# SSD decay path: running sums broadcast through a DRAM scratch instead of a selector matmul, decay arithmetic moved later in the attention phase, and part of the hidden-state split moved to GpSimd

A Trainium2 kernel in Tile, reviewed for correctness before it was run.

## The reference

~~~python
import math
import jax, jax.numpy as jnp
from jax import lax
import numpy as np
D_MODEL = 1024
BATCH = 1
SEQ = 1024
DEPTH = 1
N_META = 16
BLOCK = 128
N_PAD = BLOCK - N_META
SB_HEADS = 8
SB_HEAD_DIM = 64
SB_WIDTH = SB_HEADS * SB_HEAD_DIM
SSM_HEADS = 16
SSM_HEAD_DIM = 64
SSM_WIDTH = SSM_HEADS * SSM_HEAD_DIM
SSM_GROUPS = 2
SSM_STATE = 128
CONV_K = 4
CONV_CH = SSM_WIDTH + 2 * SSM_GROUPS * SSM_STATE
MLA_HEADS = 8
Q_LORA = 384
KV_LORA = 256
QK_NOPE = 64
QK_ROPE = 32
V_HEAD = 64
MLA_WIDTH = MLA_HEADS * V_HEAD
ROPE_BASE = 10000.0
MIX_WIDTH = SB_WIDTH + SSM_WIDTH + MLA_WIDTH
D_FF = -(-8 * D_MODEL // (3 * 256)) * 256
IN_SPLITS = (SB_WIDTH, SB_WIDTH, SB_WIDTH, SSM_WIDTH, CONV_CH, SSM_HEADS, Q_LORA, KV_LORA, QK_ROPE)
IN_DIM = 3 * SB_WIDTH + SSM_WIDTH + CONV_CH + SSM_HEADS + Q_LORA + KV_LORA + QK_ROPE
EPS = 1e-6
kernel_name = "hymba_sb_ssd_mla_hybrid"
F32 = jnp.float32
def rmsnorm(x, g):
    xf = x.astype(F32)
    y = xf * lax.rsqrt(jnp.mean(xf * xf, axis=-1, keepdims=True) + EPS)
    return (y * g.astype(F32)).astype(x.dtype)
def rope_tables(length):
    pos = (jnp.arange(length) - N_PAD).astype(F32)
    inv = ROPE_BASE ** (-jnp.arange(0, QK_ROPE, 2, dtype=F32) / QK_ROPE)
    ang = pos[:, None] * inv[None, :]
    return jnp.cos(ang), jnp.sin(ang)
def apply_rope(x, cos, sin):
    xf = x.astype(F32)
    x1, x2 = jnp.split(xf, 2, axis=-1)
    return jnp.concatenate([x1 * cos - x2 * sin, x1 * sin + x2 * cos], axis=-1).astype(x.dtype)
def sweep_query_blocks(block_fn, q):
    b, L, h, d = q.shape
    nb = L // BLOCK
    qb = jnp.moveaxis(q.reshape(b, nb, BLOCK, h, d), 1, 0)
    starts = jnp.arange(nb) * BLOCK
    out = lax.map(lambda a: block_fn(a[0], a[1]), (qb, starts))
    return jnp.moveaxis(out, 0, 1).reshape(b, L, h, out.shape[-1])
def stick_breaking_attention(q, k, v, valid):
    L = k.shape[1]
    scale = 1.0 / math.sqrt(SB_HEAD_DIM)
    kidx = jnp.arange(L)
    kf = k.astype(F32)
    vf = v.astype(F32)
    def block(qb, start):
        qidx = start + jnp.arange(BLOCK)
        mask = (kidx[None, :] < qidx[:, None]) & valid[None, :]
        z = jnp.einsum('bqhd,bkhd->bhqk', qb.astype(F32), kf) * scale
        log_1m = jnp.where(mask, jax.nn.log_sigmoid(-z), 0.0)
        between = lax.cumsum(log_1m, axis=3, reverse=True) - log_1m
        w = jnp.exp(jnp.where(mask, jax.nn.log_sigmoid(z) + between, -jnp.inf))
        return jnp.einsum('bhqk,bkhd->bqhd', w, vf)
    return sweep_query_blocks(block, q).astype(q.dtype)
def mla_attention(q, k, v, valid):
    L = k.shape[1]
    scale = 1.0 / math.sqrt(QK_NOPE + QK_ROPE)
    kidx = jnp.arange(L)
    kf = k.astype(F32)
    vf = v.astype(F32)
    def block(qb, start):
        qidx = start + jnp.arange(BLOCK)
        mask = (kidx[None, :] <= qidx[:, None]) & valid[None, :]
        s = jnp.einsum('bqhd,bkhd->bhqk', qb.astype(F32), kf) * scale
        p = jax.nn.softmax(jnp.where(mask, s, -1e30), axis=-1)
        return jnp.einsum('bhqk,bkhd->bqhd', p, vf)
    return sweep_query_blocks(block, q).astype(q.dtype)
def ssd_chunked(xh, dt, a, bm, cm):
    b, L, H, P = xh.shape
    G, N = bm.shape[2], bm.shape[3]
    J = H // G
    nc = L // BLOCK
    X = (xh * dt[..., None]).reshape(b, nc, BLOCK, G, J, P)
    dA = (dt * a).reshape(b, nc, BLOCK, G, J)
    Acs = jnp.cumsum(dA, axis=2)
    Bc = bm.reshape(b, nc, BLOCK, G, N)
    Cc = cm.reshape(b, nc, BLOCK, G, N)
    tri = jnp.tril(jnp.ones((BLOCK, BLOCK), dtype=bool))
    seg = Acs[:, :, :, None] - Acs[:, :, None, :]
    Ldec = jnp.exp(jnp.where(tri[None, None, :, :, None, None], seg, -jnp.inf))
    CB = jnp.einsum('bclgn,bcsgn->bclsg', Cc, Bc)
    y_diag = jnp.einsum('bclsgj,bcsgjp->bclgjp', CB[..., None] * Ldec, X)
    decay = jnp.exp(Acs[:, :, -1:] - Acs)
    states = jnp.einsum('bclgn,bclgjp->bcgjpn', Bc, X * decay[..., None])
    chunk_decay = jnp.exp(Acs[:, :, -1])
    def step(carry, inp):
        cd, st = inp
        return carry * cd[..., None, None] + st, carry
    init = jnp.zeros((b, G, J, P, N), F32)
    _, prev = lax.scan(step, init, (jnp.moveaxis(chunk_decay, 1, 0), jnp.moveaxis(states, 1, 0)))
    prev = jnp.moveaxis(prev, 0, 1)
    y_off = jnp.einsum('bclgn,bcgjpn->bclgjp', Cc, prev) * jnp.exp(Acs)[..., None]
    return (y_diag + y_off).reshape(b, L, H, P)
def ssd_mixer(z, xbc, dt_raw, conv_w, conv_b, dt_bias, a_log, d_skip, norm_g, valid):
    b, L, _ = xbc.shape
    xbc = xbc * valid[None, :, None].astype(xbc.dtype)
    xbc = lax.conv_general_dilated(
        xbc, conv_w[:, None, :].astype(xbc.dtype), window_strides=(1,), padding=[(CONV_K - 1, 0)],
        dimension_numbers=('NWC', 'WIO', 'NWC'), feature_group_count=CONV_CH) + conv_b.astype(xbc.dtype)
    xbc = jax.nn.silu(xbc)
    xs, bm, cm = jnp.split(xbc, [SSM_WIDTH, SSM_WIDTH + SSM_GROUPS * SSM_STATE], axis=-1)
    xh = xs.reshape(b, L, SSM_HEADS, SSM_HEAD_DIM).astype(F32)
    bm = bm.reshape(b, L, SSM_GROUPS, SSM_STATE).astype(F32)
    cm = cm.reshape(b, L, SSM_GROUPS, SSM_STATE).astype(F32)
    dt = jax.nn.softplus(dt_raw.astype(F32) + dt_bias.astype(F32)) * valid[None, :, None].astype(F32)
    a = -jnp.exp(a_log.astype(F32))
    y = ssd_chunked(xh, dt, a, bm, cm) + xh * d_skip.astype(F32)[:, None]
    y = y.reshape(b, L, SSM_WIDTH)
    return rmsnorm(y * jax.nn.silu(z.astype(F32)), norm_g).astype(z.dtype)
def setup_inputs(seed: int = 0) -> dict:
    key = jax.random.key(seed)
    ks = jax.random.split(key, 24)
    def dense(k, shape, fan_in):
        return jax.random.normal(k, shape, F32) * fan_in ** -0.5
    def gain(k, shape):
        return 1.0 + 0.02 * jax.random.normal(k, shape, F32)
    dt0 = jnp.exp(jax.random.uniform(ks[6], (DEPTH, SSM_HEADS), F32, math.log(1e-3), math.log(1e-1)))
    return {
        "x": jax.random.normal(ks[0], (BATCH, SEQ, D_MODEL), F32),
        "meta_tokens": jax.random.normal(ks[1], (N_META, D_MODEL), F32),
        "mix_norm_g": gain(ks[2], (DEPTH, D_MODEL)),
        "w_in": dense(ks[3], (DEPTH, D_MODEL, IN_DIM), D_MODEL),
        "conv_w": dense(ks[4], (DEPTH, CONV_K, CONV_CH), CONV_K),
        "conv_b": 0.02 * jax.random.normal(ks[5], (DEPTH, CONV_CH), F32),
        "dt_bias": dt0 + jnp.log(-jnp.expm1(-dt0)),
        "a_log": jnp.log(jax.random.uniform(ks[7], (DEPTH, SSM_HEADS), F32, 1.0, 16.0)),
        "d_skip": gain(ks[8], (DEPTH, SSM_HEADS)),
        "ssm_norm_g": gain(ks[9], (DEPTH, SSM_WIDTH)),
        "q_norm_g": gain(ks[10], (DEPTH, Q_LORA)),
        "w_uq": dense(ks[11], (DEPTH, Q_LORA, MLA_HEADS * (QK_NOPE + QK_ROPE)), Q_LORA),
        "kv_norm_g": gain(ks[12], (DEPTH, KV_LORA)),
        "w_ukv": dense(ks[13], (DEPTH, KV_LORA, MLA_HEADS * (QK_NOPE + V_HEAD)), KV_LORA),
        "w_out": dense(ks[14], (DEPTH, MIX_WIDTH, D_MODEL), MIX_WIDTH),
        "ffn_norm_g": gain(ks[15], (DEPTH, D_MODEL)),
        "w_gate": dense(ks[16], (DEPTH, D_MODEL, D_FF), D_MODEL),
        "w_up": dense(ks[17], (DEPTH, D_MODEL, D_FF), D_MODEL),
        "w_down": dense(ks[18], (DEPTH, D_FF, D_MODEL), D_FF),
        "final_norm_g": gain(ks[19], (D_MODEL,)),
    }
def reference(x, meta_tokens, mix_norm_g, w_in, conv_w, conv_b, dt_bias, a_log, d_skip, ssm_norm_g,
              q_norm_g, w_uq, kv_norm_g, w_ukv, w_out, ffn_norm_g, w_gate, w_up, w_down, final_norm_g):
    b = x.shape[0]
    dt = x.dtype
    h = jnp.concatenate([
        jnp.zeros((b, N_PAD, D_MODEL), dt),
        jnp.broadcast_to(meta_tokens.astype(dt)[None], (b, N_META, D_MODEL)),
        x], axis=1)
    L = h.shape[1]
    valid = jnp.arange(L) >= N_PAD
    cos, sin = rope_tables(L)
    split_at = [int(o) for o in np.cumsum(IN_SPLITS)[:-1]]
    for i in range(DEPTH):
        hn = rmsnorm(h, mix_norm_g[i])
        proj = hn @ w_in[i].astype(dt)
        sb_q, sb_k, sb_v, ssm_z, ssm_xbc, ssm_dt, c_q, c_kv, k_r = jnp.split(proj, split_at, axis=-1)
        o_sb = stick_breaking_attention(
            sb_q.reshape(b, L, SB_HEADS, SB_HEAD_DIM),
            sb_k.reshape(b, L, SB_HEADS, SB_HEAD_DIM),
            sb_v.reshape(b, L, SB_HEADS, SB_HEAD_DIM), valid).reshape(b, L, SB_WIDTH)
        o_ssm = ssd_mixer(ssm_z, ssm_xbc, ssm_dt, conv_w[i], conv_b[i], dt_bias[i], a_log[i],
                          d_skip[i], ssm_norm_g[i], valid)
        q = (rmsnorm(c_q, q_norm_g[i]) @ w_uq[i].astype(dt)).reshape(b, L, MLA_HEADS, QK_NOPE + QK_ROPE)
        q_nope, q_rope = jnp.split(q, [QK_NOPE], axis=-1)
        q_rope = apply_rope(q_rope, cos[None, :, None, :], sin[None, :, None, :])
        kv = (rmsnorm(c_kv, kv_norm_g[i]) @ w_ukv[i].astype(dt)).reshape(b, L, MLA_HEADS, QK_NOPE + V_HEAD)
        k_nope, v_mla = jnp.split(kv, [QK_NOPE], axis=-1)
        k_rope = apply_rope(k_r, cos[None], sin[None])
        q_mla = jnp.concatenate([q_nope, q_rope], axis=-1)
        k_mla = jnp.concatenate(
            [k_nope, jnp.broadcast_to(k_rope[:, :, None, :], (b, L, MLA_HEADS, QK_ROPE))], axis=-1)
        o_mla = mla_attention(q_mla, k_mla, v_mla, valid).reshape(b, L, MLA_WIDTH)
        h = h + jnp.concatenate([o_sb, o_ssm, o_mla], axis=-1) @ w_out[i].astype(dt)
        fn = rmsnorm(h, ffn_norm_g[i])
        h = h + (jax.nn.silu(fn @ w_gate[i].astype(dt)) * (fn @ w_up[i].astype(dt))) @ w_down[i].astype(dt)
    return rmsnorm(h, final_norm_g)[:, BLOCK:, :]
_drawn_inputs = setup_inputs
def setup_inputs(seed=0):
    import zlib
    import numpy as np
    out = dict(_drawn_inputs(seed))
    spreads = {}
    factors = {'mix_norm_g': 2.806,
     'conv_b': 3.101,
     'd_skip': 64.0,
     'ssm_norm_g': 15.896,
     'q_norm_g': 8.0,
     'kv_norm_g': 8.0,
     'ffn_norm_g': 4.675,
     'final_norm_g': 8.068}
    for name, (base, spread) in spreads.items():
        noise = np.random.default_rng([zlib.crc32(name.encode()), seed]).standard_normal(out[name].shape)
        drawn = base * np.exp(spread * noise) if base else spread * noise
        out[name] = __import__('jax').numpy.asarray(drawn.astype(out[name].dtype))
    for name, factor in factors.items():
        out[name] = (out[name] * factor).astype(out[name].dtype)
    return out
~~~

## The kernel before

This version passed the check below.

Parts that the change does not touch are left out, as marked.

~~~python
import math
from contextlib import ExitStack
import numpy as np
import concourse.bass as bass
import concourse.tile as tile
from concourse import mybir
from concourse.masks import make_identity
from concourse._compat import with_exitstack
F32 = mybir.dt.float32
F32R = mybir.dt.float32r
BF16 = mybir.dt.bfloat16
AF = mybir.ActivationFunctionType
ALU = mybir.AluOpType
AX = mybir.AxisListType
PSUM = bass.MemoryType.PSUM
DRAM = bass.MemoryType.DRAM
D = 1024
KT = D // 128
SEQ = 1024
META = 16
T = SEQ + META
NQ = SEQ // 128
SB_HEADS = 8
MLA_HEADS = 8
SSM_HEADS = 16
CONV_CH = 1536
NCONV = CONV_CH // 128
Q_LORA = 384
KV_LORA = 256
D_FF = 2816
NF = D_FF // 128
NPLAIN = 2
EPS = 1e-6
NEG = -1e30
CH_ALL = [(0, 272), (272, 384), (656, 384)]
CH_REAL = [(0, 512), (512, 512)]
CH_SHORT = [(0, 384), (384, 384), (768, 256)]
BLOCKS = [(0, META)] + [(META + 128 * b, 128) for b in range(NQ)]
# ... lines 39 to 50 left out
def tile_hybrid_block(ctx: ExitStack, tc: tile.TileContext, a: dict):
    nc = tc.nc
    act, dve, pool, pe, sp = nc.scalar, nc.vector, nc.gpsimd, nc.tensor, nc.sync
    PE, DVE, ACT, SP = (getattr(mybir.EngineType, e) for e in ("PE", "DVE", "Activation", "SP"))
    def last_on(engine):
        return next(i for i in reversed(nc.cur_bb.bb.instructions) if i.engine == engine)
    def f32(ap):
        return ap.bitcast(F32)
    dram = ctx.enter_context(tc.tile_pool(name="dram", bufs=1, space=DRAM))
    const = ctx.enter_context(tc.tile_pool(name="const", bufs=1))
    wa = ctx.enter_context(tc.tile_pool(name="wa", bufs=2))
    s_vsb = dram.tile([T + 1, 512], F32, name="s_vsb")
    s_osbh = dram.tile([4, 128, SEQ], F32, name="s_osbh")
    s_osbl = dram.tile([4, 128, SEQ], F32, name="s_osbl")
    s_omla = dram.tile([4, 128, SEQ], F32, name="s_omla")
    s_ossm = dram.tile([8, 128, SEQ], F32, name="s_ossm")
    s_h = dram.tile([8, 128, SEQ], F32, name="s_h")
    s_hops = dram.tile([NF // 2, 8, 128, 512], F32, name="s_hops")
    s_w2 = dram.tile([NF // 2, 128, 512], F32, name="s_w2")
    s_hid = dram.tile([2 * NPLAIN, 128, SEQ], F32, name="s_hid")
    s_y = dram.tile([8, 128, SEQ], F32, name="s_y")
    s_xs = dram.tile([NCONV, 128, T], F32, name="s_xs")
    s_ckv = dram.tile([2, 128, T], F32, name="s_ckv")
    s_cq = dram.tile([3, 128, SEQ], F32, name="s_cq")
    s_kr = dram.tile([64, T], F32, name="s_kr")
    s_krot = dram.tile([32, T], F32, name="s_krot")
    s_kn = dram.tile([4, 128, T], F32, name="s_kn")
    s_qn = dram.tile([4, 128, SEQ], F32, name="s_qn")
    s_qr = dram.tile([2, 128, SEQ], F32, name="s_qr")
    s_v = dram.tile([9, 128, 512], F32, name="s_v")
    s_inv = dram.tile([MLA_HEADS, SEQ], F32, name="s_inv")
    scratch = wa.tile([128, 1024], F32, tag="wraw", bufs=1, name="masks")
    make_identity(nc, scratch[:, 0:128])
    identr = const.tile([128, 128], F32R, name="identr")
    act.copy(identr, scratch[:, 0:128])
    ident = f32(identr)
    ones = const.tile([128, 128], F32, name="ones")
    dve.memset(ones, 1.0)
    halfcol = const.tile([128, 1], F32, name="halfcol")
    dve.memset(halfcol, 0.5)
    mhalf = const.tile([128, 9], F32, name="mhalf")
    dve.memset(mhalf, -0.5)
    sb_mask = const.tile([128, T], F32, name="sb_mask")
    mla_mask = const.tile([128, 512], F32, name="mla_mask")
# ... lines 95 to 101 left out
    gmix = const.tile([128, KT], F32, name="gmix")
    sp.dma_start(gmix, a["gmix"])
    def load_w(src, cols=1024, wp=None, make=None):
        wp = wp or wa
        raw = wp.tile([128, 1024], F32, tag="wraw", bufs=1, name="wraw")
        sp.dma_start(raw[:, :cols], src)
        hi = make("whi") if make else wp.tile([128, 1024], F32R, tag="whi", name="whi")
        act.copy(hi[:, :cols], raw[:, :cols])
        lo = make("wlo") if make else wp.tile([128, 1024], F32R, tag="wlo", name="wlo")
        pool.tensor_tensor(lo[:, :cols], raw[:, :cols], f32(hi[:, :cols]), op=ALU.subtract)
        return hi, lo
    def dense_fm(dpool, w, nkt, m, mov, chunks, evac):
        hi, lo = w
        for c0, n in chunks:
            ps = dpool.tile([128, 512], F32, tag="d", name="d_ps")
# ... lines 117 to 125 left out
    def token_rstd(cols, ps, squares, blocks, width, bufs=1):
# ... lines 127 to 132 left out
        r = cols.tile([128, nb], F32, tag=f"rc{nb}", bufs=bufs, name="rc")
        e0 = 0
        if blocks[0][1] < 128:
# ... lines 136 to 138 left out
            e0 = 1
        dve.tensor_scalar(r[:, e0:nb], ps[:, e0:nb], 1.0 / width, EPS, ALU.mult, ALU.add)
        pool.tensor_tensor(r, r, mhalf[:, :nb], op=ALU.pow)
        return r
    def spread(row, r, blocks, t0):
        for e, (b0, w) in enumerate(blocks):
            pe.matmul(
                row[:, b0 - t0 : b0 - t0 + w], r[:w, e : e + 1].to_broadcast([w, 128]), ident[:w, :w], start=True, stop=True
            )
    dpool = ctx.enter_context(tc.tile_pool(name="dpsum", bufs=2, space=PSUM))
    tp_st = ExitStack()
    tp = tp_st.enter_context(tc.tile_pool(name="tp", bufs=2, space=PSUM))
    def bank():
        return dpool.tile([128, 512], F32, tag="d", name="d_ps")
    hn_stack = ExitStack()
    ctx_sb = ExitStack()
    keep = hn_stack.enter_context(tc.tile_pool(name="keep", bufs=1))
    AT = keep.tile([128, 9, 16], F32, name="AT")
    DT = keep.tile([128, 9, 16], F32, name="DT")
    A3 = keep.tile([80, T], BF16, name="A3")
    tri = keep.tile([128, 128], F32, name="tri")
    fl = hn_stack.enter_context(tc.tile_pool(name="fl", bufs=2))
    def fill_tile(tag, name):
        return fl.tile([128, 388 if tag == "craw" else 384], F32, tag=tag, name=name)
    hnp = hn_stack.enter_context(tc.tile_pool(name="hnp", bufs=1))
    HH = [hnp.tile([128, T], F32R, name=f"hnh{k}") for k in range(KT)]
    HL = [hnp.tile([128, T], F32R, name=f"hnl{k}") for k in range(KT)]
    p0_st = ExitStack()
    p0 = p0_st.enter_context(tc.tile_pool(name="p0", bufs=1))
    ps0 = p0_st.enter_context(tc.tile_pool(name="ps0", bufs=1, space=PSUM))
    sbq = ctx_sb.enter_context(tc.tile_pool(name="sbq", bufs=4, side="right", reuse_waits="tile"))
    sbv = ctx_sb.enter_context(tc.tile_pool(name="sbv", bufs=2, side="right", reuse_waits="tile"))
    xT = p0.tile([128, KT, T], F32, name="xT")
    raws = [sbq.tile([128, 1024], F32, tag=tag, name="raw") for tag in ("KS", "KS", "K", "K")]
    sqs = [sbq.tile([128, 1024], F32, tag="Q", name="sqs") for _ in range(2)]
    def value_tile(name):
        return sbv.tile([128, 2304], F32R, tag="V", name=name)
# ... lines 176 to 210 left out
    def chunk_rstd(i, acc):
        n = CH_ALL[i][1]
        blocks = [(t0 - CH_ALL[i][0], w) for t0, w in BLOCKS[3 * i : 3 * i + 3]]
        ssum = ps0.tile([128, 4], F32, tag="ssum", name="ssum")
        with tc.high_priority(offset=200):
            r = token_rstd(p0, ssum, [acc], blocks, D, bufs=3)
            rrow = ps0.tile([128, 512], F32, tag="rrow", bufs=1, name="rrow")
            spread(rrow, r, blocks, 0)
            row = p0.tile([128, 384], F32, tag="row", bufs=3, name="row")
            act.copy(row[:, :n], rrow[:, :n])
        return r, row
    def normalise(i, row):
        c0, n = CH_ALL[i]
        c = slice(c0, c0 + n)
        for k in range(KT):
            hn = xT[:, k, c]
            dve.scalar_tensor_tensor(hn, hn, gmix[:, k : k + 1], row[:, :n], ALU.mult, ALU.mult)
            act.copy(HH[k][:, c], hn)
            dve.tensor_tensor(HL[k][:, c], hn, f32(HH[k][:, c]), op=ALU.subtract)
    pool.memset(tri, 1.0)
# ... lines 231 to 233 left out
    def hn_mov(kt, c0, n):
        return HH[kt][:, c0 : c0 + n], HL[kt][:, c0 : c0 + n]
    def hn_real(kt, c0, n):
        return HH[kt][:, META + c0 : META + c0 + n], HL[kt][:, META + c0 : META + c0 + n]
    def meta_tiles(work):
        tiles = [work.tile([128, 256], F32R, tag=f"pm{e}", bufs=1, name="pm") for e in range(2)]
# ... lines 240 to 242 left out
    def weighted_values(tp, pvp, work, j, rows, V, hh, dram_out, pm, base=None):
        pe_even, pe_odd = rows
        out = pvp.tile([128, 512], F32, tag="pv", name="pv")
        def accumulate(blk, ph, pl, c, n, last):
            if last:
                pe.matmul(out[:64, :n], V[:, blk, hh, 0:64], pl[:, c : c + n], start=False, stop=False)
                pe.matmul(out[:, :n], V[:, blk, hh, :], ph[:, c : c + n], start=False, stop=True)
            else:
                pe.matmul(out[:, :n], V[:, blk, hh, :], ph[:, c : c + n], start=False, stop=False)
                pe.matmul(out[:64, :n], V[:, blk, hh, 0:64], pl[:, c : c + n], start=False, stop=False)
        def split(pt, n):
            nb = 4 if work is not sbb else 2
            ph = work.tile([128, 512], F32R, tag="ph", bufs=nb, name="ph")
            pl = work.tile([128, 512], F32R, tag="pl", bufs=nb, name="pl")
# ... lines 257 to 259 left out
        pt = tp.tile([128, 512], F32, tag="tp", name="ptm")
# ... lines 261 to 265 left out
        for g in range(j + 1):
            last = g == j
            pt = tp.tile([128, 512], F32, tag="tp", name="ptg")
# ... lines 269 to 277 left out
        half = work.tile([64, 256], F32, tag="half", bufs=1, name="half")
# ... lines 279 to 285 left out
        oT = work.tile([64, 256], F32, tag="oT", bufs=2, name="oT")
# ... lines 287 to 295 left out
        else:
            hi, lo = (work.tile([64, 256], F32R, tag=f"oT{x}", bufs=2, name="oTs") for x in "hl")
# ... lines 298 to 311 left out
    def values_tile(work):
        V = work.tile([128, 2304], F32R, tag="V", name="V")
        pool.memset(f32(V[:, 0:256]), 0.0)
        return V.rearrange("p (b h d) -> p b h d", b=9, h=2)
    def load_values(work, src, p, stage):
        cols = slice(128 * p, 128 * (p + 1))
        V = values_tile(work)
        for b0, parts in value_parts():
            raw = stage.tile([128, 5, 2, 64], F32, tag="vst", bufs=1, name="vst")
# ... lines 321 to 327 left out
    def load_value_steps(work, stage, p):
        cols = slice(128 * p, 128 * (p + 1))
        V = values_tile(work)
        last = work.tile([128, 2, NQ], F32, tag="vlast", name="vlast")
        for half in (slice(0, 64), slice(64, 128)):
            for h in range(2):
                c0 = 128 * p + 64 * h
                src = s_vsb[META + 128 :: 128, c0 : c0 + 64].rearrange("b d -> d b")
                sp.dma_start(last[half, h], src)
        for b0, parts in value_parts():
            raw = stage.tile([128, 5, 2, 64], F32, tag="vst", bufs=1, name="vst")
            prev = stage.tile([128, 5, 2, 64], F32, tag="vsp", bufs=1, name="vsp")
            for rows, bs in parts:
                t0, _ = BLOCKS[b0 + bs.start]
                nb, n = bs.stop - bs.start, rows.stop - rows.start
                for dst, r0 in ((raw, 1 + t0), (prev, t0)):
                    src = s_vsb[r0 : r0 + nb * n, cols].rearrange("(b p) (h d) -> p b h d", p=n, h=2)
                    sp.dma_start(dst[rows, bs], src)
            for rows, bs in parts:
                pool.tensor_tensor(raw[rows, bs], prev[rows, bs], raw[rows, bs], op=ALU.subtract)
                split_values(V, raw, rows, slice(b0 + bs.start, b0 + bs.stop), bs)
        return V, last
    def step_sizes():
        NC = 9 * 16
        pt = tp.tile([128, 512], F32, tag="tp", name="dtt")
        def dt_evac(ps, c0, n):
            dtx = fill_tile("cacc", "dtx")
            act.activation(dtx[:16, :n], ps[0:16, :n], AF.Identity, bias=dtb)
            krt = fill_tile("csig", "krt")
            act.copy(krt[:96, :n], ps[:96, :n])
            act.dma_start(s_kr[:, c0 : c0 + n], krt[32:96, :n])
# ... lines 359 to 362 left out
        dx = fill_tile("cacc", "dx")[:, :NC]
        d1 = fill_tile("craw", "d1")[:, :NC]
        d2 = fill_tile("csig", "d2")[:, :NC]
        dve.memset(dx[:, 0:16], 0.0)
        dve.tensor_copy(dx[:META, 0:16], pt[:META, 0:16])
        dve.tensor_copy(dx[:, 16:NC], pt[:, 16:NC])
        dtv = DT.rearrange("p b h -> p (b h)")
        act.activation(d1, dx, AF.Abs)
        act.activation(d1, d1, AF.Exp, scale=-1.0)
        act.activation(acol, acol, AF.Exp)
        dve.tensor_scalar(d2, d1, 2.0, None, ALU.add)
        dve.reciprocal(d2, d2)
        dve.tensor_tensor(d1, d1, d2, op=ALU.mult)
        dve.tensor_tensor(d2, d1, d1, op=ALU.mult)
        dve.tensor_scalar(dtv, d2, 1.0 / 17, None, ALU.mult)
        for k in (15, 13, 11, 9, 7, 5, 3):
            dve.scalar_tensor_tensor(dtv, dtv, 1.0 / k, d2, ALU.add, ALU.mult)
        dve.scalar_tensor_tensor(dtv, dtv, 1.0, d1, ALU.add, ALU.mult)
        dve.tensor_scalar(dtv, dtv, 2.0, None, ALU.mult)
        dve.scalar_tensor_tensor(dtv, dx, 0.0, dtv, ALU.max, ALU.add)
        dve.tensor_scalar(acol, acol, -1.0, None, ALU.mult)
        d13 = d1.rearrange("p (b h) -> p b h", h=16)
        dve.tensor_tensor(d13, DT, acol.unsqueeze(1).to_broadcast([128, 9, 16]), op=ALU.mult)
        return d1
    def running_sums(d1):
        NC = 9 * 16
        pt = tp.tile([128, 512], F32, tag="tp", name="acum")
        pe.matmul(pt[:, :NC], tri, d1, start=True, stop=True)
        dve.tensor_copy(AT.rearrange("p b h -> p (b h)"), pt[:, :NC])
        pool.memset(A3, 0.0)
        for i, (t0, n) in enumerate(CH_ALL):
            acs = fill_tile("craw" if i == 2 else "cacc", "acs")[:16]
            pt = tp.tile([128, 512], F32, tag="tp", name="acst")
            for b in range(3 * i, 3 * i + 3):
                b0, w = BLOCKS[b]
                pe.transpose(pt[:16, b0 - t0 : b0 - t0 + w], AT[:w, b, :], ident[:w, :w])
            c = slice(t0, t0 + n)
            act.copy(acs[:, :n], pt[:16, :n])
            dve.tensor_copy(A3[0:16, c], acs[:, :n])
            dve.tensor_tensor(acs[:, :n], acs[:, :n], A3[0:16, c], op=ALU.subtract)
            dve.tensor_copy(A3[32:48, c], acs[:, :n])
            a2 = fl.tile([16, 384], BF16, tag="csig", name="a2")
            dve.tensor_copy(a2[:, :n], acs[:, :n])
            dve.tensor_tensor(acs[:, :n], acs[:, :n], a2[:, :n], op=ALU.subtract)
            dve.tensor_copy(A3[64:80, c], acs[:, :n])
    def conv_unit(u):
        lead = 4
        def evac(ps, t0, m):
            c0 = 0 if t0 == 0 else t0 + lead
            n = m - (c0 - t0)
            acc = fill_tile("cacc", "cacc")
            act.activation(
                acc[:, :n], ps[:, m - n : m], AF.Identity, scale=cw[:, u, 3:4], bias=cb[:, u : u + 1]
            )
            for k in range(3):
# ... lines 418 to 422 left out
                )
            sg = fill_tile("csig", "csig")
            act.activation(sg[:, :n], acc[:, :n], AF.Sigmoid)
            pool.tensor_tensor(sg[:, :n], sg[:, :n], acc[:, :n], op=ALU.mult)
# ... lines 427 to 470 left out
    def sb_values(g, w, blocks, r=None, banks=None):
        for e, b in enumerate(blocks):
# ... lines 473 to 475 left out
            elif e % 2:
                ps = tp.tile([128, 512], F32, tag="tp", name="v_ps")
            else:
                ps = banks.tile([128, 512], F32, tag="v", bufs=2, name="v_ps")
# ... lines 480 to 486 left out
            with tc.high_priority(offset=1000):
                vs = fl.tile([128, 256], F32, tag="vs", name="vs")
# ... lines 489 to 493 left out
    def sb_project(p):
        Q = [sbq.tile([128, SEQ], F32R, tag="Q", name="Q") for _ in range(2)]
        K = [sbq.tile([128, T], F32R, tag="K", name="K") for _ in range(2)]
        KS = [sbq.tile([128, T], F32R, tag="KS", name="KS") for _ in range(2)]
# ... lines 498 to 520 left out
    def first_pair(name):
        return [wa.tile([128, 1024], F32R, tag=tag, name=name) for tag in ("whi", "wlo")]
# ... lines 523 to 534 left out
    zrow = fl.tile([128, 256], F32, tag="vs", name="zrow")[0:1]
# ... lines 536 to 538 left out
    cw = fl.tile([128, NCONV, 4], F32, bufs=1, name="cw")
    cb = fl.tile([128, NCONV], F32, bufs=1, name="cb")
    dtb = fl.tile([16, 1], F32, bufs=1, name="dtb")
    acol = fl.tile([128, 16], F32, bufs=1, name="acol")
# ... lines 543 to 576 left out
    with ctx_sb as st:
        sbb = st.enter_context(tc.tile_pool(name="sbb", bufs=2, side="right", reuse_waits="tile"))
        sc = st.enter_context(tc.tile_pool(name="sc1", bufs=3, space=PSUM, reuse_waits="tile"))
        pvp = st.enter_context(tc.tile_pool(name="pv1", bufs=1, space=PSUM, reuse_waits="tile"))
        def sb_row(Qh, Kh, KSh, i):
            n_all = META + 128 * (i + 1)
            cm = sbb.tile([128, T], F32, tag="cm", bufs=4, name="cm")
            qs = Qh[:, 128 * i : 128 * (i + 1)]
            chunks = key_chunks(i)
            for c0, n in chunks[::-1]:
                ps = sc.tile([128, 512], F32, tag="sc", name="sc_ps")
                pe.matmul(ps[:, :n], qs, Kh[:, c0 : c0 + n], start=True, stop=False)
                pe.matmul(ps[:, :n], qs, KSh[:, c0 : c0 + n], start=False, stop=True)
                act.activation(cm[:, c0 : c0 + n], ps[:, :n], AF.Sigmoid, scale=-0.125)
            rev = cm[:, 0:n_all][:, ::-1]
            dve.tensor_tensor_scan(rev, rev, sb_mask[:, T - n_all :][:, ::-1], 1.0, ALU.mult, ALU.max)
            return cm
        pms = meta_tiles(sbb)
        def sb_attend(p, proj, values):
            Q, K, KS = proj
            for h in range(2):
                for j in range(NQ // 2):
                    rows = [sb_row(Q[h], K[h], KS[h], 2 * j + e) for e in range(2)]
                    weighted_values(tp, pvp, sbb, j, rows, values[0], h, [x[p, 64 * h : 64 * (h + 1)] for x in (s_osbh, s_osbl)], pms[j % 2], values[1])
                    if p == 0 and h == 0 and j == 0:
                        with tc.issue_after(last_on(PE)):
                            running_sums(decays)
        values = load_value_steps(sbv, sbb, 0)
        decays = step_sizes()
# ... lines 606 to 617 left out
    real = [(128 * b, 128) for b in range(NQ)]
    def spread_row(row, r, blocks, chunks, scale=1.0):
        for c0, m in chunks:
            ps = bank()
            inside = [e for e, b in enumerate(blocks) if c0 <= b[0] < c0 + m]
            spread(ps, r[:, inside[0] : inside[-1] + 1], [blocks[e] for e in inside], c0)
            act.activation(row[:, c0 : c0 + m], ps[:, :m], AF.Copy, scale=scale)
    def heads(ap, h=8):
        return ap.rearrange("p (h d) -> p h d", h=h)
    ga = ctx.enter_context(tc.tile_pool(name="ga", bufs=1, side="right", reuse_waits="tile"))
    grow = ga.tile([128, T], F32, name="grow")
    with ExitStack() as st:
        la = st.enter_context(tc.tile_pool(name="la", bufs=1, side="right", reuse_waits="tile"))
        p2_st = ExitStack()
        p2 = p2_st.enter_context(tc.tile_pool(name="p2", bufs=2, side="right", reuse_waits="tile"))
        rps = st.enter_context(tc.tile_pool(name="rps", bufs=2, space=PSUM, reuse_waits="tile"))
        yps = st.enter_context(tc.tile_pool(name="yps", bufs=2, space=PSUM, reuse_waits="tile"))
        seli = p2.tile([80, 16], F32, bufs=1, name="seli")
        sp.dma_start(seli, a["sel"])
        sel = p2.tile([80, 16, 128], BF16, bufs=1, name="sel")
        dve.tensor_copy(sel, seli.unsqueeze(2).to_broadcast([80, 16, 128]))
        dsk = p2.tile([128, 8], F32, bufs=1, name="dsk")
        sp.dma_start(dsk, a["d_skip"])
        S = [p2.tile([128, 512], F32, bufs=1, name=f"S{g}") for g in range(2)]
        def ssd_chunk(c):
            n = META if c == 0 else 128
            t0 = 0 if c == 0 else META + 128 * (c - 1)
            xs = p2.tile([128, 8, 128], F32, tag="xs", name="xs")
            bc = p2.tile([128, 4, 128], F32, tag="bc", name="bc")
            sp.dma_start(bc[:, :, :n], s_xs[8:12, :, t0 : t0 + n].rearrange("j p t -> p j t"))
            sp.dma_start(xs[:, :, :n], s_xs[0:8, :, t0 : t0 + n].rearrange("j p t -> p j t"))
            if c > 0:
                y = p2.tile([128, 8, 128], F32, tag="y", name="y")
                pool.tensor_tensor(y, xs, dsk.unsqueeze(2).to_broadcast([128, 8, 128]), op=ALU.mult)
            X = p2.tile([128, D], F32, tag="X", name="X")
            Xd = p2.tile([128, D], F32, tag="Xd", bufs=1, name="Xd")
            for g in range(2):
                gs = slice(512 * g, 512 * (g + 1))
                hs = slice(8 * g, 8 * g + 8)
                pt = tp.tile([128, 512], F32, tag="tp", name="xtp")
                for e in range(4):
                    pe.transpose(pt[:n, e * 128 : (e + 1) * 128], xs[:, 4 * g + e, :n], ident)
                dve.tensor_tensor(
                    heads(X[:n, gs]), heads(pt[:n]), DT[:n, c, hs].unsqueeze(2).to_broadcast([n, 8, 64]), op=ALU.mult
                )
            if c < 8:
                btok = p2.tile([128, 256], F32, tag="btok", bufs=1, name="btok")
                pt = tp.tile([128, 512], F32, tag="tp", name="btp")
# ... lines 666 to 668 left out
            for g in range(2):
                gs = slice(512 * g, 512 * (g + 1))
                hs = slice(8 * g, 8 * g + 8)
                cd = p2.tile([128, 8], F32, tag="cd", name="cd")
                dec = p2.tile([128, 8], F32, tag="dec", name="dec")
                L = p2.tile([128, 8, 128], F32, tag="L", name="L")
                ea = p2.tile([128, 4, 128], F32, tag="yt", bufs=1, name="ea")
                for q in range(2):
                    R = rps.tile([128, 4, 128], F32, tag="R", name="R")
                    qs = slice(4 * q, 4 * q + 4)
                    for h in range(4):
                        pe.matmul(R[:, h, :n], sel[:, 8 * g + 4 * q + h, :], A3[:, t0 : t0 + n], start=True, stop=True)
                    if c < 8:
                        act.activation(cd[:, qs], R[:, :, n - 1], AF.Exp)
                        dve.tensor_tensor(
                            dec[:n, qs], R[:n, :, n - 1], AT[:n, c, 8 * g + 4 * q : 8 * g + 4 * q + 4], op=ALU.subtract
                        )
                    if c > 0:
                        for e in range(2):
                            half = slice(64 * e, 64 * e + 64)
                            act.activation(ea[half, 2 * q : 2 * q + 2], R[half, e::2, :], AF.Exp)
                        for h in range(4):
                            hh = 4 * q + h
                            act.activation(
                                L[:, hh, :], R[:, h, :], AF.Relu, scale=-1.0,
                                bias=AT[:, c, 8 * g + hh : 8 * g + hh + 1],
                            )
                if c < 8:
                    act.activation(dec[:n], dec[:n], AF.Exp)
                    pool.tensor_tensor(
                        heads(Xd[:n, gs]), heads(X[:n, gs]), dec[:n].unsqueeze(2).to_broadcast([n, 8, 64]), op=ALU.mult
                    )
                if c > 0:
                    act.activation(L, L, AF.Exp, scale=-1.0)
                    pcb = tp.tile([128, 512], F32, tag="tp", name="cbp")
                    pe.matmul(pcb[:, :128], bc[:, g, :], bc[:, 2 + g, :], start=True, stop=True)
                    cbm = p2.tile([128, 128], F32, tag="cbm", name="cbm")
                    dve.tensor_tensor(cbm, pcb[:, :128], tri, op=ALU.mult)
                    dve.tensor_tensor(L, L, cbm.unsqueeze(1).to_broadcast([128, 8, 128]), op=ALU.mult)
                    yo = yps.tile([128, 512], F32, tag="y", name="yo")
                    for j in range(4):
                        ts = slice(128 * j, 128 * (j + 1))
                        pe.matmul(yo[:, ts], S[g][:, ts], bc[:, 2 + g, :], start=True, stop=True)
                    dve.tensor_tensor(ea, ea, yo.rearrange("p (j t) -> p j t", j=4), op=ALU.mult)
                if c < 8:
                    sps = yps.tile([128, 512], F32, tag="y", name="sps")
# ... lines 715 to 722 left out
                if c > 0:
                    yd = yps.tile([128, 512], F32, tag="y", name="yd")
# ... lines 725 to 740 left out
        gq = la.tile([128, 3], F32, name="gq")
        gkv = la.tile([128, 2], F32, name="gkv")
        sp.dma_start(gq, a["q_g"])
        sp.dma_start(gkv, a["kv_g"])
        def row_tile(name):
            return la.tile([128, T], F32, tag="lraw", bufs=4, name=name)
        def latent(src, nt, n, gain, r, blocks, chunks, scale=1.0):
            H, L = [], []
            for u in range(nt):
                raw = row_tile("lraw")
                sp.dma_start(raw[:, :n], src[u])
                hi = la.tile([128, T], F32R, tag="lat", bufs=6, name="lhi")
                lo = la.tile([128, T], F32R, tag="lat", bufs=6, name="llo")
# ... lines 754 to 759 left out
            row = la.tile([128, T], F32, tag="lrow", bufs=1, name="lrow")
# ... lines 761 to 816 left out
    def h_tile(name, dt=F32):
        return hp.tile([128, SEQ], dt, tag="h", name=name)
    def hid_tile(name, dt=F32R):
        return hid.tile([128, SEQ], dt, tag="hid", name=name)
    def h_tile(name, dt=F32):
        return hp.tile([128, SEQ], dt, tag="h", name=name)
    with ExitStack() as st:
        ml = st.enter_context(tc.tile_pool(name="ml", bufs=2, side="right", reuse_waits="tile"))
        mr = st.enter_context(tc.tile_pool(name="mr", bufs=2, side="right", reuse_waits="tile"))
        sc = st.enter_context(tc.tile_pool(name="sc4", bufs=3, space=PSUM, reuse_waits="tile"))
        pvp = st.enter_context(tc.tile_pool(name="pv4", bufs=1, space=PSUM, reuse_waits="tile"))
        def mla_load(h):
# ... lines 829 to 833 left out
            ):
                raw = ml.tile([128, T], F32, tag="st", name="st")
                for src, r0, r1 in parts:
                    sp.dma_start(raw[r0:r1, :cols], src)
                hi = ml.tile([128, T], F32R, tag=f"hi{cols}", name="mhi")
                lo = ml.tile([128, T], F32R, tag=f"lo{cols}", name="mlo")
# ... lines 840 to 844 left out
        def mla_row(proj, i, total):
            QH, QL, KH, KL = proj
            n_all = META + 128 * (i + 1)
            pr = mr.tile([128, T], F32, tag="pr", bufs=4, name="pr")
# ... lines 849 to 852 left out
            sm = mr.tile([128, 8], F32, tag="sm", bufs=6, name="sm")
            banks = []
            for x, (c0, n) in enumerate(chunks):
                ps = sc.tile([128, 512], F32, tag="sc", name="sc_ps")
# ... lines 857 to 879 left out
        def mla_head(c):
            nonlocal V
            p, h = c // 2, c % 2
            if h == 0:
                V = load_values(mr, s_v, p, ml)
            proj = mla_load(c)
            inv = mr.tile([128, NQ], F32, tag="inv", bufs=2, name="inv")
# ... lines 887 to 892 left out
        def inverse_sums(c, inv, i0, i1):
            n = i1 - i0
            pt = tp.tile([128, 512], F32, tag="tp", name="invt")
            pe.transpose(pt[:n, 0:128], inv[:, i0:i1], ident)
            rows = mr.tile([NQ, 128], F32, tag="invr", bufs=1, name="invr")[:n]
            dve.reciprocal(rows, pt[:n, 0:128])
            sp.dma_start(s_inv[c, 128 * i0 : 128 * i1].rearrange("(i p) -> i p", p=128), rows)
        V = None
# ... lines 901 to 907 left out
        hp = h_st.enter_context(tc.tile_pool(name="hp", bufs=8, reuse_waits="tile"))
        gssm = ga.tile([128, KT], F32, name="gssm")
# ... lines 910 to 912 left out
        xr = xr_st.enter_context(tc.tile_pool(name="xr", bufs=10, reuse_waits="tile"))
        def xr_tile(dt=F32R):
            return xr.tile([128, 1024], dt, tag="raw", name="raw")
        def xr_raw():
            return xr.tile([128, 1024], F32, tag="tmp", bufs=2, name="xraw")
        def out_rows(src, k0, nk, weights):
            H, L = [], []
# ... lines 920 to 949 left out
    pp = ctx.enter_context(tc.tile_pool(name="pp", bufs=6, space=PSUM, reuse_waits="tile"))
    HALF = (slice(0, 512), slice(512, 1024))
    def ffn_bank():
        return pp.tile([128, 512], F32, tag="b", name="b_ps")
# ... lines 954 to 960 left out
    UH, UL = {}, {}
    cols = ctx.enter_context(tc.tile_pool(name="cols", bufs=1, side="right", reuse_waits="tile"))
    gffn = cols.tile([128, KT], F32, name="gffn")
    sp.dma_start(gffn, a["ffn_g"])
    gfin = cols.tile([128, KT], F32, name="gfin")
    sp.dma_start(gfin, a["fin_g"])
    hid = ctx.enter_context(tc.tile_pool(name="hid", bufs=9, side="right", reuse_waits="tile"))
    hic = ctx.enter_context(tc.tile_pool(name="hic", bufs=1, side="right", reuse_waits="tile"))
    hib = ctx.enter_context(tc.tile_pool(name="hib", bufs=2, side="right", reuse_waits="tile"))
    tq = ctx.enter_context(tc.tile_pool(name="tq", bufs=10, side="right", reuse_waits="tile"))
    ub_st = ExitStack()
    ub = ub_st.enter_context(tc.tile_pool(name="ub", bufs=5, side="right", reuse_waits="tile"))
    ue = ub_st.enter_context(tc.tile_pool(name="ue", bufs=2, side="right", reuse_waits="tile"))
    uc = ub_st.enter_context(tc.tile_pool(name="uc", bufs=1, side="right", reuse_waits="tile"))
    def q_tile(name):
        return tq.tile([128, 512], F32, tag="q", name=name)
# ... lines 977 to 989 left out
    def hid_tile(name, dt=F32R):
# ... lines 991 to 993 left out
        return pl.tile([128, SEQ], dt, tag="hid", bufs=bufs, name=name)
    def raw_tile(pl, src=None, dt=F32):
        t = pl.tile([128, 1024], dt, tag="raw", bufs={"ub": 5, "ue": 2, "uc": 1}.get(pl.name, 8), name="raw")
# ... lines 997 to 1031 left out
    f1a = f1_st.enter_context(tc.tile_pool(name="f1a", bufs=1, reuse_waits="tile"))
    f1x = f1_st.enter_context(tc.tile_pool(name="f1x", bufs=6, reuse_waits="tile"))
    def f1_tile(pl, tag, bufs, cols=512, dt=F32):
        return pl.tile([128, cols], dt, tag=tag, bufs=bufs, name=tag)
# ... lines 1036 to 1038 left out
    class GateUp:
# ... lines 1040 to 1043 left out
        def load_early(self):
            for src in (a["w_gate"], a["w_up"]):
                raw = wa.tile([128, 1024], F32, tag="wraw", bufs=1, name="wraw")
# ... lines 1047 to 1052 left out
        def load(self, first=True):
            for j, src in enumerate((a["w_gate"], a["w_up"])):
# ... lines 1055 to 1062 left out
                hi = wa.tile([128, 1024], F32R, tag="whi", name="whi")
                lo = wa.tile([128, 1024], F32R, tag="wlo", name="wlo")
                split(hi, lo, raw[0], pool)
                self.w.append({1: (hi[:, HALF[0]], lo[:, HALF[0]]), 2: (hi[:, HALF[1]], lo[:, HALF[1]])})
        def sums(self):
            if self.p == 0:
                self.s2 = [q_tile("s2") for _ in range(2)]
            else:
                both = wa.tile([128, 1024], F32, tag="wraw", bufs=1, name="s2")
# ... lines 1072 to 1125 left out
        def top_first(self):
            A = self.A = [ffn_bank() for _ in range(2)]
# ... lines 1128 to 1136 left out
        def rest(self):
            B = [ffn_bank() for _ in range(2)]
# ... lines 1139 to 1145 left out
            C = [ffn_bank() for _ in range(2)]
# ... lines 1147 to 1162 left out
    NP = NF // 2
# ... lines 1164 to 1271 left out
    for p in range(1, NP):
# ... lines 1273 to 1278 left out
        if p == NP - 1:
            ub_st.close()
            fr = ctx.enter_context(tc.tile_pool(name="fr", bufs=1, side="right", reuse_waits="tile"))
# ... lines 1282 to 1284 left out
    fo = ctx.enter_context(tc.tile_pool(name="fo", bufs=1, reuse_waits="tile"))
    f2 = ctx.enter_context(tc.tile_pool(name="f2", bufs=1, reuse_waits="tile"))
# ... lines 1287 to 1292 left out
    def operand():
        nonlocal nop
        t = fo.tile([128, 1024], F32R, tag="op", bufs=4, name="op") if nop % 16 >= 12 else hid_tile("op")
        nop += 1
        return t
    hT = [f2.tile([128, SEQ], F32, name=f"hF{k}") for k in range(KT)]
    both = wa.tile([128, 1024], F32, tag="wraw", bufs=1, name="E1")
    E1 = [t[:, s] for t in (grow, both) for s in HALF]
    pending = []
    def operands(i, p):
# ... lines 1303 to 1322 left out
        if i == 1 and p < NPLAIN + 2:
            hi, lo = (wa.tile([128, 1024], F32R, tag=f"w{x}", name=f"w{x}") for x in ("hi", "lo"))
# ... lines 1325 to 1341 left out
    A = banks4()
# ... lines 1343 to 1345 left out
    B = banks4()
# ... lines 1347 to 1358 left out
    C = banks4()
# ... lines 1360 to 1387 left out
    def last_part(t0, n, by_pe=False, between=None):
# ... lines 1389 to 1413 left out
        with tc.high_priority(offset=1000):
            if sums:
                r = ga.tile([128, len(blocks)], F32, tag="rl", name="rl")
# ... lines 1417 to 1427 left out
    def last_norm(t0, n, row, by_pool, ng):
# ... lines 1429 to 1431 left out
        for o in range(KT):
            if o % ng == 0:
                t = f2.tile([128, 1024], F32, tag="raw", bufs=8, name="outt")[:, : ng * n].rearrange("p (o t) -> p o t", o=ng)
# ... lines 1435 to 1441 left out
    rstds = wa.tile([128, 1024], F32, tag="wraw", bufs=1, name="rstds")
# ... lines 1443 to 1453 left out
def _layout(x, meta_tokens, mix_norm_g, w_in, conv_w, conv_b, dt_bias, a_log, d_skip, ssm_norm_g,
            q_norm_g, w_uq, kv_norm_g, w_ukv, w_out, ffn_norm_g, w_gate, w_up, w_down, final_norm_g):
    xn = np.concatenate([meta_tokens, x[0]], axis=0)
    wi = w_in[0]
    o = np.cumsum([0, 512, 512, 512, 1024, 1536, 16, Q_LORA, KV_LORA, 32])
    sbq, sbk, sbv, wz, wxbc, wdt, wcq, wckv, wkr = (wi[:, o[i] : o[i + 1]] for i in range(9))
    zero = np.zeros((D, 16), np.float32)
    wdt96 = np.concatenate([wdt, zero, wkr, wkr[:, 16:], wkr[:, :16]], axis=1)
    sbv = sbv.reshape(2, 4, 128, 2, 256).transpose(3, 0, 2, 1, 4).reshape(2, 2, 128, 1024)
    uq = w_uq[0].reshape(Q_LORA, 8, 96)
    uq = np.concatenate(
        [uq[:, :, :64].reshape(Q_LORA, 512), uq[:, :, 64:80].reshape(Q_LORA, 128), uq[:, :, 80:].reshape(Q_LORA, 128)],
        axis=1,
    )
    ukv = w_ukv[0].reshape(KV_LORA, 8, 128)
    ukv = np.concatenate([ukv[:, :, :64].reshape(KV_LORA, 512), ukv[:, :, 64:].reshape(KV_LORA, 512)], axis=1)
    pos = np.arange(T, dtype=np.float32)
    inv = (np.float32(10000.0) ** (-np.arange(0, 32, 2, dtype=np.float32) / np.float32(32))).astype(np.float32)
    ang = (pos[:, None] * inv[None, :]).astype(np.float32)
    cos, sin = np.cos(ang).T.astype(np.float32), np.sin(ang).T.astype(np.float32)
    sel = np.zeros((80, 16), np.float32)
    for r in (0, 32, 64):
        sel[r : r + 16] = np.eye(16)
    return {
# ... lines 1478 to 1490 left out
        "a_log": a_log[0],
        "d_skip": _cols(np.repeat(d_skip[0], 64)),
        "ssm_g": _cols(ssm_norm_g[0]),
        "q_g": _cols(q_norm_g[0]),
# ... lines 1495 to 1503 left out
        "fin_g": _cols(final_norm_g),
        "k_tab": np.concatenate([cos, cos, -sin, sin], axis=0),
        "q_cos": np.tile(cos[:, META:], (8, 1)),
        "q_sin": np.tile(sin[:, META:], (8, 1)),
        "sel": sel,
    }
def kernel(**inputs):
    import concourse.bacc as bacc
    from concourse.bass_utils import run_bass_kernel_spmd
    arrays = {
        k: np.ascontiguousarray(v) for k, v in _layout(**{k: np.asarray(v) for k, v in inputs.items()}).items()
    }
    nc = bacc.Bacc("TRN2", target_bir_lowering=False, num_devices=1, dynamic_dma_scratch_size=4096)
    aps = {
        k: nc.dram_tensor(f"in_{k}_dram", v.shape, mybir.dt.from_np(v.dtype), kind="ExternalInput").ap()
        for k, v in arrays.items()
    }
    aps["out"] = nc.dram_tensor("out_0_dram", (KT, 128, SEQ), F32, kind="ExternalOutput").ap()
    with tile.TileContext(nc, schedule_with_timeline_sim=True) as tc:
        tile_hybrid_block(tc, aps)
    r = run_bass_kernel_spmd(nc, [{f"in_{k}_dram": v for k, v in arrays.items()}], core_ids=[0])
    o = r.results[0]["out_0_dram"].reshape(D, SEQ)
    return np.ascontiguousarray(o.T).reshape(1, SEQ, D)
~~~

## The change

The running sums of the SSD decays were split into three bf16 parts and spread over the partitions by selector matmuls into PSUM. The new version writes them once in fp32 to a DRAM scratch `s_sum` and loads each chunk's rows back with a partition-broadcast DMA into SBUF. This frees the tensor engine and two PSUM banks, which go to `yps`. The step-size arithmetic is held back until the second head pair of the stick-breaking attention, queued behind that work on PE, DVE and ACT, and half of the `HL` subtractions go to GpSimd.

~~~diff
--- before.py
+++ after.py
@@ -77,8 +77,9 @@
     s_kn = dram.tile([4, 128, T], F32, name="s_kn")
     s_qn = dram.tile([4, 128, SEQ], F32, name="s_qn")
     s_qr = dram.tile([2, 128, SEQ], F32, name="s_qr")
     s_v = dram.tile([9, 128, 512], F32, name="s_v")
+    s_sum = dram.tile([9, 16, 128], F32, name="s_sum")
     s_inv = dram.tile([MLA_HEADS, SEQ], F32, name="s_inv")
     scratch = wa.tile([128, 1024], F32, tag="wraw", bufs=1, name="masks")
     make_identity(nc, scratch[:, 0:128])
     identr = const.tile([128, 128], F32R, name="identr")
@@ -154,9 +155,8 @@
     ctx_sb = ExitStack()
     keep = hn_stack.enter_context(tc.tile_pool(name="keep", bufs=1))
     AT = keep.tile([128, 9, 16], F32, name="AT")
     DT = keep.tile([128, 9, 16], F32, name="DT")
-    A3 = keep.tile([80, T], BF16, name="A3")
     tri = keep.tile([128, 128], F32, name="tri")
     fl = hn_stack.enter_context(tc.tile_pool(name="fl", bufs=2))
     def fill_tile(tag, name):
         return fl.tile([128, 388 if tag == "craw" else 384], F32, tag=tag, name=name)
@@ -225,9 +225,9 @@
         for k in range(KT):
             hn = xT[:, k, c]
             dve.scalar_tensor_tensor(hn, hn, gmix[:, k : k + 1], row[:, :n], ALU.mult, ALU.mult)
             act.copy(HH[k][:, c], hn)
-            dve.tensor_tensor(HL[k][:, c], hn, f32(HH[k][:, c]), op=ALU.subtract)
+            (pool if k % 2 else dve).tensor_tensor(HL[k][:, c], hn, f32(HH[k][:, c]), op=ALU.subtract)
     pool.memset(tri, 1.0)
     pool.affine_select(
         out=tri, in_=tri, pattern=[[1, 128]], compare_op=ALU.is_ge, fill=0.0, base=0, channel_multiplier=-1
     )
@@ -346,8 +346,9 @@
             for rows, bs in parts:
                 pool.tensor_tensor(raw[rows, bs], prev[rows, bs], raw[rows, bs], op=ALU.subtract)
                 split_values(V, raw, rows, slice(b0 + bs.start, b0 + bs.stop), bs)
         return V, last
+    dx = keep.tile([128, 9 * 16], F32, name="dx")
     def step_sizes():
         NC = 9 * 16
         pt = tp.tile([128, 512], F32, tag="tp", name="dtt")
         def dt_evac(ps, c0, n):
@@ -359,14 +360,15 @@
             for b, (t0, w) in enumerate(BLOCKS):
                 if c0 <= t0 < c0 + n:
                     pe.transpose(pt[:w, b * 16 : b * 16 + 16], dtx[:16, t0 - c0 : t0 - c0 + w], ident[:16, :16])
         dense_fm(dpool, load_w(a["w_dt"], KT * 96), KT, 96, hn_mov, CH_ALL, dt_evac)
-        dx = fill_tile("cacc", "dx")[:, :NC]
-        d1 = fill_tile("craw", "d1")[:, :NC]
-        d2 = fill_tile("csig", "d2")[:, :NC]
         dve.memset(dx[:, 0:16], 0.0)
         dve.tensor_copy(dx[:META, 0:16], pt[:META, 0:16])
         dve.tensor_copy(dx[:, 16:NC], pt[:, 16:NC])
+    def decay_steps():
+        NC = 9 * 16
+        d1 = fill_tile("craw", "d1")[:, :NC]
+        d2 = fill_tile("csig", "d2")[:, :NC]
         dtv = DT.rearrange("p b h -> p (b h)")
         act.activation(d1, dx, AF.Abs)
         act.activation(d1, d1, AF.Exp, scale=-1.0)
         act.activation(acol, acol, AF.Exp)
@@ -388,24 +390,20 @@
         NC = 9 * 16
         pt = tp.tile([128, 512], F32, tag="tp", name="acum")
         pe.matmul(pt[:, :NC], tri, d1, start=True, stop=True)
         dve.tensor_copy(AT.rearrange("p b h -> p (b h)"), pt[:, :NC])
-        pool.memset(A3, 0.0)
         for i, (t0, n) in enumerate(CH_ALL):
             acs = fill_tile("craw" if i == 2 else "cacc", "acs")[:16]
             pt = tp.tile([128, 512], F32, tag="tp", name="acst")
             for b in range(3 * i, 3 * i + 3):
                 b0, w = BLOCKS[b]
                 pe.transpose(pt[:16, b0 - t0 : b0 - t0 + w], AT[:w, b, :], ident[:w, :w])
-            c = slice(t0, t0 + n)
             act.copy(acs[:, :n], pt[:16, :n])
-            dve.tensor_copy(A3[0:16, c], acs[:, :n])
-            dve.tensor_tensor(acs[:, :n], acs[:, :n], A3[0:16, c], op=ALU.subtract)
-            dve.tensor_copy(A3[32:48, c], acs[:, :n])
-            a2 = fl.tile([16, 384], BF16, tag="csig", name="a2")
-            dve.tensor_copy(a2[:, :n], acs[:, :n])
-            dve.tensor_tensor(acs[:, :n], acs[:, :n], a2[:, :n], op=ALU.subtract)
-            dve.tensor_copy(A3[64:80, c], acs[:, :n])
+            if i == 0:
+                sp.dma_start(s_sum[0, :, :META], acs[:, :META])
+            nb = min(3, n // 128)
+            src = acs[:, n - 128 * nb : n].rearrange("h (b t) -> h b t", b=nb)
+            sp.dma_start(s_sum[3 * i + 3 - nb : 3 * i + 3].rearrange("b h t -> h b t"), src)
     def conv_unit(u):
         lead = 4
         def evac(ps, t0, m):
             c0 = 0 if t0 == 0 else t0 + lead
@@ -597,13 +595,13 @@
             for h in range(2):
                 for j in range(NQ // 2):
                     rows = [sb_row(Q[h], K[h], KS[h], 2 * j + e) for e in range(2)]
                     weighted_values(tp, pvp, sbb, j, rows, values[0], h, [x[p, 64 * h : 64 * (h + 1)] for x in (s_osbh, s_osbl)], pms[j % 2], values[1])
-                    if p == 0 and h == 0 and j == 0:
-                        with tc.issue_after(last_on(PE)):
-                            running_sums(decays)
+                    if p == 1 and h == 0 and j == 1:
+                        with tc.issue_after(last_on(PE)), tc.issue_after(last_on(DVE)), tc.issue_after(last_on(ACT)):
+                            running_sums(decay_steps())
         values = load_value_steps(sbv, sbb, 0)
-        decays = step_sizes()
+        step_sizes()
         convs = [8, 9, 10, 11, 0, 1, 2, 3, 4, 5, 6, 7]
         for p in range(4):
             sb_attend(p, proj, values)
             if p < 3:
@@ -629,14 +627,9 @@
     with ExitStack() as st:
         la = st.enter_context(tc.tile_pool(name="la", bufs=1, side="right", reuse_waits="tile"))
         p2_st = ExitStack()
         p2 = p2_st.enter_context(tc.tile_pool(name="p2", bufs=2, side="right", reuse_waits="tile"))
-        rps = st.enter_context(tc.tile_pool(name="rps", bufs=2, space=PSUM, reuse_waits="tile"))
-        yps = st.enter_context(tc.tile_pool(name="yps", bufs=2, space=PSUM, reuse_waits="tile"))
-        seli = p2.tile([80, 16], F32, bufs=1, name="seli")
-        sp.dma_start(seli, a["sel"])
-        sel = p2.tile([80, 16, 128], BF16, bufs=1, name="sel")
-        dve.tensor_copy(sel, seli.unsqueeze(2).to_broadcast([80, 16, 128]))
+        yps = st.enter_context(tc.tile_pool(name="yps", bufs=4, space=PSUM, reuse_waits="tile"))
         dsk = p2.tile([128, 8], F32, bufs=1, name="dsk")
         sp.dma_start(dsk, a["d_skip"])
         S = [p2.tile([128, 512], F32, bufs=1, name=f"S{g}") for g in range(2)]
         def ssd_chunk(c):
@@ -672,28 +665,21 @@
                 cd = p2.tile([128, 8], F32, tag="cd", name="cd")
                 dec = p2.tile([128, 8], F32, tag="dec", name="dec")
                 L = p2.tile([128, 8, 128], F32, tag="L", name="L")
                 ea = p2.tile([128, 4, 128], F32, tag="yt", bufs=1, name="ea")
-                for q in range(2):
-                    R = rps.tile([128, 4, 128], F32, tag="R", name="R")
-                    qs = slice(4 * q, 4 * q + 4)
-                    for h in range(4):
-                        pe.matmul(R[:, h, :n], sel[:, 8 * g + 4 * q + h, :], A3[:, t0 : t0 + n], start=True, stop=True)
-                    if c < 8:
-                        act.activation(cd[:, qs], R[:, :, n - 1], AF.Exp)
-                        dve.tensor_tensor(
-                            dec[:n, qs], R[:n, :, n - 1], AT[:n, c, 8 * g + 4 * q : 8 * g + 4 * q + 4], op=ALU.subtract
+                R = p2.tile([128, 8, 128], F32, tag="R", bufs=4, name="R")
+                sp.dma_start(R[:, :, :n], s_sum[c, hs, :n].partition_broadcast(128))
+                if c < 8:
+                    act.activation(cd, R[:, :, n - 1], AF.Exp)
+                    dve.tensor_tensor(dec[:n], R[:n, :, n - 1], AT[:n, c, hs], op=ALU.subtract)
+                if c > 0:
+                    for e in range(2):
+                        half = slice(64 * e, 64 * e + 64)
+                        act.activation(ea[half], R[half, e::2, :], AF.Exp)
+                    for h in range(8):
+                        act.activation(
+                            L[:, h, :], R[:, h, :], AF.Relu, scale=-1.0, bias=AT[:, c, 8 * g + h : 8 * g + h + 1]
                         )
-                    if c > 0:
-                        for e in range(2):
-                            half = slice(64 * e, 64 * e + 64)
-                            act.activation(ea[half, 2 * q : 2 * q + 2], R[half, e::2, :], AF.Exp)
-                        for h in range(4):
-                            hh = 4 * q + h
-                            act.activation(
-                                L[:, hh, :], R[:, h, :], AF.Relu, scale=-1.0,
-                                bias=AT[:, c, 8 * g + hh : 8 * g + hh + 1],
-                            )
                 if c < 8:
                     act.activation(dec[:n], dec[:n], AF.Exp)
                     pool.tensor_tensor(
                         heads(Xd[:n, gs]), heads(X[:n, gs]), dec[:n].unsqueeze(2).to_broadcast([n, 8, 64]), op=ALU.mult
@@ -1470,11 +1456,8 @@
     pos = np.arange(T, dtype=np.float32)
     inv = (np.float32(10000.0) ** (-np.arange(0, 32, 2, dtype=np.float32) / np.float32(32))).astype(np.float32)
     ang = (pos[:, None] * inv[None, :]).astype(np.float32)
     cos, sin = np.cos(ang).T.astype(np.float32), np.sin(ang).T.astype(np.float32)
-    sel = np.zeros((80, 16), np.float32)
-    for r in (0, 32, 64):
-        sel[r : r + 16] = np.eye(16)
     return {
         "xT": xn.T.reshape(KT, 128, T),
         "gmix": _cols(mix_norm_g[0]),
         "w_sbv": sbv,
@@ -1504,9 +1487,8 @@
         "fin_g": _cols(final_norm_g),
         "k_tab": np.concatenate([cos, cos, -sin, sin], axis=0),
         "q_cos": np.tile(cos[:, META:], (8, 1)),
         "q_sin": np.tile(sin[:, META:], (8, 1)),
-        "sel": sel,
     }
 def kernel(**inputs):
     import concourse.bacc as bacc
     from concourse.bass_utils import run_bass_kernel_spmd
~~~

## The check

The check is the build for the chip, then a run in the instruction-level simulator with its race detector on. The run must end, and the outputs must be finite and agree with the reference within bounds. The ways it can end:

A. it passes
B. a data race: two accesses to the same memory (SBUF, PSUM or DRAM) that nothing orders, a PSUM bank conflict among them
C. a semaphore race: a wait that different increments can meet, or an increment or clear that is not ordered with a wait and can change what the wait sees
D. deadlock or hang: instructions wait on each other for ever, whether the build finds the cycle, the simulator stops, or the run times out
E. NaN or inf turns up in an output or on the way
F. wrong values: finite, but they differ from the reference by more than the check allows
G. a read of memory that was never written or still holds another tile's data, or an access out of bounds
H. the build refuses the kernel: no space, an operand or instruction that the hardware rules do not allow, or a check of the builder such as low-precision accumulation
I. the chip stops the program with an error

## The review, before the run

**DRAM scratch, the newest data path.** `CH_ALL` is (0,272), (272,384), (656,384).
- For i=0, `s_sum[0, :, :META]` takes columns 0:16. Then `nb = min(3, 272 // 128) = 2`, the source is columns 16:272, and the target is `s_sum[1:3]`.
- For i=1 and i=2, nb=3, the source is columns 0:384, and the targets are `s_sum[3:6]` and `s_sum[6:9]`.
- All nine blocks are written once, and no two writes overlap.
- The reader takes `s_sum[c, hs, :n]` with n=16 for c=0 and n=128 otherwise. The unwritten tail `s_sum[0, :, 16:]` is never read.
- `s_sum` is a pool tile, so the framework orders its DMA writes before the broadcast reads, as it does for `s_xs`.
- No dtype changes on the way, so HWDGE is legal. Descriptors are at most 128×8 runs.

**R indexing.** Previously, for q, `ea[half, 2q:2q+2]` took heads 4q+e and 4q+e+2. Now `R[half, e::2, :]` gives head 2j+e to slot j, which is the same map. `cd`, `dec` and `L` use `hs` and `8 * g + h`, matching AT's columns. For c=0 only `R[:, :, 15]` is read, and it has been loaded. All of R is loaded when c>0.

**Numerics.** R now holds the same fp32 values as AT, in place of a three-term bf16 sum, so differences on the diagonal are zero. The `Relu` clamp still bounds the exponent, and `exp(R)` still sees non-positive sums.

**Split of `step_sizes`.** `dx` now lives in `keep`, so it survives the conv units that recycle `cacc`. Columns 0:16 are cleared before the META rows are copied in. `decay_steps` keeps the tail of the old function and still returns `d1`. `acol` is exponentiated once. AT and DT are complete before `ssd_chunk`, because the branch p==1, h==0, j==1 is reached exactly once.

**Slots and deadlock.** `d1` is `craw`, `d2` is `csig`, and `acs` is `cacc`, `cacc`, `craw`, each tag with two slots. The last reader of `d1` is the `acum` matmul, traced before any `acs`. For the moved decay work, every dependency, slot and `issue_after` edge points to earlier-traced work, so it forms no cycle. Later `tp` tiles may stall behind `acum`, which costs only time. The `acs` DMAs are tracked readers, so the slots are not reused early.

**PSUM.** Before: dpool 2, tp 2, rps 2, yps 2. After: dpool 2, tp 2, yps 4. Both total eight banks. No visible tile comes from `rps` any more.

**SBUF, the place that deserves the least trust.** R adds 4×4096 = 16384 B per partition.
- Left side: const 7360, wa 20480, keep 2336, fl 11680, hnp 66560, total 108416.
- Right side: ga about 4224; la about 45920 (lraw 16640, lat 24960, lrow 4160, small columns); p2 about 65696. Total 115840.
- The sum is about 224200. With `dynamic_dma_scratch_size=4096` the budget is 224 KiB − 4 KiB = 225280, taking that argument as bytes per partition. The Trainium skill's SBUF page gives the 224 KiB active size.
- About 1.1 KB remains. It fits partly because `A3` (2080 B) and `sel` (4096 B) are gone.
- The old attention phase already needed about 217 KB, above the default 208 KiB, which supports this reading of the budget.

**GpSimd subtraction.** `load_w` already writes an F32R low part with `pool.tensor_tensor`. All operands here are in SBUF, and the read after `act.copy` is a tracked dependency.

**Leftover names.** The visible uses of `sel`, `seli`, `A3` and `rps` are all removed, and `a["sel"]` is dropped together with its reader. `DVE` and `ACT` are already defined.

Chances: A 86%, B 2%, C 1%, D 3%, E 1%, F 2%, G 1%, H 4%, I 0%.

Forecast: A

## The result

The version passed the check. It also gave the right result on a Trainium2 chip.

## Why

The verdict is settled: the build finished, the simulator run ended within bounds with the race detector on, and a chip gave the right result. The reasons below are read from the code. No run with a part left out is shown, so none of the slips described was run.

**Coverage of the DRAM scratch.** For the chunk of 272 columns, `if i == 0` writes columns 0:16 to `s_sum[0, :, :META]`. `nb = min(3, n // 128)` then gives 2, so columns 16:272 go to `s_sum[1:3]`.

The two chunks of 384 columns fill blocks 3:6 and 6:9. The reader takes `s_sum[c, hs, :n]`, with n = 16 for c = 0. Every byte read was therefore written, although columns 16:128 of block 0 never are.

Leaving out the `i == 0` write would have left unwritten memory to be read for `cd` and `dec`, which use `R[:, :, n - 1]`. Loading 128 columns at c = 0 would have read unwritten DRAM too. Not run.

**Order through DRAM.** `acs` is written by `act.copy(acs[:, :n], pt[:16, :n])`, read by the `sp.dma_start` into `s_sum`, and later read back by `sp.dma_start(R[:, :, :n], s_sum[c, hs, :n].partition_broadcast(128))`. `acs` is a tile of the `fl` pool and `s_sum` a tile of the `dram` pool, so both dependencies are tracked.

The Trainium skill's DMA page says that placing two DMAs on one queue does not order a read after a write. The tracked wait is what matters, not the shared SP queue. A raw DRAM buffer outside the tracking would have lost it. Not run.

**Head order.** The old code put heads 4q+e and 4q+e+2 into `ea[half, 2 * q : 2 * q + 2]`. The new `act.activation(ea[half], R[half, e::2, :], AF.Exp)` puts head 2j+e in slot j, the same map over eight heads. The bias column `8 * g + h` and the slice `hs` agree with it. A contiguous slice such as `0:4` would have given finite but wrong values. Not run.

**Numbers.** The old spread added three bf16 parts of each sum. The new one copies the fp32 value, so `R` and `AT` come from the same bits, up to the PE transpose. The `Relu` clamp before the second `Exp` is unchanged.

**Lifetime of the step inputs.** `step_sizes()` now runs well before `decay_steps()`, and later fills use the two `cacc` slots. `dx = keep.tile([128, 9 * 16], F32, name="dx")` takes this data out of that rotation. Left as a `cacc` tile, it would have held one of the two slots from `step_sizes` until the second pair. Not run.

`d1` and `d2` are allocated only in `decay_steps`. The last reader of `d1`, the `acum` matmul, comes before the first `acs` in code order.

**Deferred issue.** The condition `p == 1 and h == 0 and j == 1` holds once. The edges of the three `issue_after` blocks point at instructions already traced, and so do the data dependencies, so they form no cycle.

**Space.** PSUM keeps eight banks: `dpool` 2, `tp` 2, and four for `yps` in place of `rps` 2 plus `yps` 2. In SBUF, `R` adds 4 × 4096 = 16384 B per partition, while `A3` and `sel` give back 2080 and 4096. The build found room. How much is left is not settled, because the review's margin of about 1.1 KB rests on its own reading of the scratch size and of which pools are open together.

**GpSimd split.** The odd `HL` tiles use the same operation, with the same kind of operands, as `load_w` already did on `pool`.

## On a chip

A simulator pass is not a measurement of the chip. The Trainium skill's DMA page says that the data has landed once a DMA's full semaphore increment has arrived, and its ScalarE page reports measured `Exp` errors of up to 165 ULP. Here a Trainium2 run also gave the right result, but no count of runs or error size is shown, so how often it would repeat rests on nothing shown.

## The review in hindsight

The forecast was right. A central step was the block-by-block walk of `s_sum`: "All nine blocks are written once, and no two writes overlap", followed by "The unwritten tail `s_sum[0, :, 16:]` is never read". That closed a fault particular to the new path, an unwritten or misplaced row.

Writing out the head map for `R[half, e::2, :]` closed one possible wrong-value fault. Noting that `dx` had moved to `keep` closed the slot question for that tile.

The SBUF total was rightly named the least trusted place, and the build bears out that the kernel fits. One step there is thin: "The old attention phase already needed about 217 KB" is given without its terms, so a reader cannot check it, although it carries the argument for the larger budget. The visible tiles of `sbq`, `sbv` and `sbb` plus the left-side pools do add up to roughly that figure. The 1.1 KB margin itself remains unconfirmed by the pass.

## What to carry to other kernels

When an on-chip broadcast is replaced by a round trip through DRAM, list each block written and each block read with real column numbers, including the short first block, and check that the scratch is a tracked tile. When work is moved later, find every tile that must now live longer and move it out of any tag that rotates in between, or count the slot that it will hold there. When data moves from PSUM to SBUF, recount both budgets, and compare the old and new index maps slot by slot.
